# A change to a kernel

A Trainium2 kernel in Tile. Each change is traced through the code before it is run; then its result is given, and at the end why.

## The inputs

From the reference program:

~~~python
D_MODEL = 2048
BATCH = 1
SEQ = 512
DEPTH = 1
N_MIXERS = 4
PLE_DIM = 256
EPS = 1e-6
BLOCK = 128
SWA_HEADS = 32
SWA_KV_HEADS = 4
SWA_HEAD_DIM = 64
SWA_GROUP = SWA_HEADS // SWA_KV_HEADS
SWA_WIDTH = SWA_HEADS * SWA_HEAD_DIM
SWA_KV_WIDTH = SWA_KV_HEADS * SWA_HEAD_DIM
WINDOW = 128
REL_BUCKETS = 32
REL_MAX_DIST = 128
CONV_WIDTH = D_MODEL
CONV_TAPS = 3
SSM_WIDTH = D_MODEL
SSM_GROUP = 16
SSM_STATE = 64
SSM_GROUPS = SSM_WIDTH // SSM_GROUP
DT_MIN = 1e-3
DT_MAX = 1e-1
FOX_HEADS = 32
FOX_HEAD_DIM = 64
FOX_WIDTH = FOX_HEADS * FOX_HEAD_DIM
kernel_name = 'hybrid_swa_conv_s5_fox_trunk'
~~~

The reference program's inputs, by name, type and shape:

~~~text
x: float32 [1, 512, 2048]
p: float32 [1, 1, 512, 256]
norm_g: float32 [1, 2048]
final_g: float32 [2048]
rel_bias: float32 [32, 32]
swa_w_in: float32 [1, 2048, 4608]
swa_w_out: float32 [1, 2048, 2048]
swa_sinks: float32 [1, 32]
conv_w_in: float32 [0, 2048, 8192]
conv_kernel: float32 [0, 3, 2048]
conv_w_out: float32 [0, 2048, 2048]
ssm_w_in: float32 [0, 2048, 4096]
ssm_lam_re: float32 [0, 128, 64]
ssm_lam_im: float32 [0, 128, 64]
ssm_log_dt: float32 [0, 128]
ssm_b_re: float32 [0, 128, 64, 16]
ssm_b_im: float32 [0, 128, 64, 16]
ssm_c_re: float32 [0, 128, 16, 64]
ssm_c_im: float32 [0, 128, 16, 64]
ssm_d: float32 [0, 2048]
ssm_w_glu: float32 [0, 2048, 4096]
ssm_b_glu: float32 [0, 4096]
ssm_w_out: float32 [0, 2048, 2048]
fox_w_in: float32 [0, 2048, 8192]
fox_w_fg: float32 [0, 2048, 32]
fox_b_fg: float32 [0, 32]
fox_w_out: float32 [0, 2048, 2048]
ple_proj: float32 [1, 256, 2048]
ple_norm: float32 [1, 2048]
ple_gate: float32 [1, 2048, 2048]
~~~

## The kernel

This version passes the check below. Parts that the changes do not touch are left out, as marked.

~~~python
from contextlib import ExitStack
from functools import partial as partial_of
import numpy as np
import concourse.bass as bass
import concourse.tile as tile
from concourse import mybir
from concourse.masks import make_identity
from concourse._compat import with_exitstack
F32 = mybir.dt.float32
F32R = mybir.dt.float32r
AF = mybir.ActivationFunctionType
ALU = mybir.AluOpType
AX = mybir.AxisListType
PSUM = bass.MemoryType.PSUM
D = 2048
S = 512
P = 128
KC = D // P
NB = S // P
HEADS = 32
KVH = 4
HD = 64
PAIRS = HEADS // 2
TWOS = PAIRS // 2
HB = P // 2
UNITS = S // HB
BUCKETS = 32
MAX_DIST = 128
WINDOW = 128
PLE = 256
EPS = 1e-6
MASKED = -3.0e38
TOEP = 384
WARM = 34
PAD = 32
def bucket_of(dist):
    exact = BUCKETS // 2
    d = np.maximum(dist, 1).astype(np.float32)
    large = exact + (
        np.log(d / exact) / np.log(MAX_DIST / exact) * (BUCKETS - exact)
    ).astype(np.int32)
    large = np.minimum(large, BUCKETS - 1)
    return np.where(dist < exact, dist, large).astype(np.int32)
@with_exitstack
def trunk_kernel(ctx: ExitStack, tc: tile.TileContext, a: dict):
    nc = tc.nc
    def pool(name, bufs=1, **kw):
        return ctx.enter_context(tc.tile_pool(name=name, bufs=bufs, **kw))
    ctx.enter_context(tc.manual_schedule(engines={mybir.EngineType.PE, mybir.EngineType.SP}))
    const = pool("const")
    psum = pool("psum", bufs=2, space=PSUM)
    banks_s = ExitStack()
    others = {"s": banks_s.enter_context(tc.tile_pool(name="psum_s", bufs=2, space=PSUM))}
    const.tile([P, PAD], F32, name="pad")
    pn = const.tile([P, KC], F32, name="pn")
# ... lines 56 to 59 left out
    more = mid.enter_context(tc.tile_pool(name="more", bufs=KC // 2))
    def quarter(name):
        return whole.tile([P, 4, S], F32, tag="quarter", name=name)
    def bank(name, tag):
        return others.get(tag, psum).tile([P, 512], F32, tag=tag, name=name)
    WE = 1024
    class Weights:
        def __init__(self, ahead):
            self.srcs, self.ahead, self.raw, self.made = [], ahead, [], []
        def add(self, src):
            self.srcs.append(src)
        def load(self, upto):
            for i in range(len(self.raw), upto):
                self.raw.append(wpool.tile([P, WE], F32, tag="wraw", name=f"wraw{i}"))
                nc.sync.dma_start(self.raw[i], self.srcs[i])
        def _make(self, i):
            self.load(i + 1)
            raw = self.raw[i]
            hi = wpool.tile([P, WE], F32R, tag="whi", name=f"whi{i}")
            lo = wpool.tile([P, WE], F32R, tag="wlo", name=f"wlo{i}")
            nc.scalar.copy(hi, raw)
            nc.vector.tensor_sub(lo, raw, hi.bitcast(F32))
            self.made.append(tuple(t.rearrange("p (k c) -> p k c", k=8) for t in (hi, lo)))
        def get(self, i):
            while len(self.made) <= min(i + self.ahead, len(self.srcs) - 1):
                self._make(len(self.made))
            return self.made[i]
    W = Weights(ahead=2)
    def mm3(ps, sh, sl, mh, ml, first, last, more=False):
        nc.tensor.matmul(ps, sh, mh, start=first, stop=False, skip_group_check=more)
        nc.tensor.matmul(ps, sh, ml, start=False, stop=False, skip_group_check=more)
        nc.tensor.matmul(ps, sl, mh, start=False, stop=last, skip_group_check=more)
    sinkb = const.tile([P, PAIRS], F32, name="sinkb")
    ident = const.tile([P, P], F32, name="ident")
    make_identity(nc, ident)
    kvq = mid.enter_context(tc.tile_pool(name="kvq", bufs=1))
    rb = kvq.tile([P, S], F32, name="rb")
    pre = ExitStack()
    start_pool = pre.enter_context(tc.tile_pool(name="start", bufs=3))
    w0s = {0: start_pool.tile([P, 768], F32, tag="w0", name="w0_0")}
    nc.scalar.dma_start(w0s[0][:, 512:], a["w_first"][0][:, 512:])
    warm = const.tile([P, 1], F32, name="warm")
    nc.vector.memset(warm, 1.0)
    nc.scalar.activation(warm, warm, AF.Sqrt)
    ones = nc.const_aps.tensor(1.0, [P, P], mybir.dt.bfloat16)
    warm_ps = bank("warm_ps", "p")
    for _ in range(WARM):
        nc.tensor.matmul(warm_ps[:, :P], ones, ones, start=True, stop=True)
    xh, xl = [], []
    q_ps = {t: bank(f"qps{t}", "p") for t in range(2)}
    kt_ps = [bank(f"ktps{t}", "s") for t in range(2)]
    v_ps = [bank(f"vps{t}", "ttoo"[t]) for t in range(NB)]
    rstd1 = const.tile([P, NB], F32, name="rstd1")
    sclq = const.tile([P, UNITS], F32, name="sclq")
    ssq1 = const.tile([P, NB], F32, name="ssq1")
    def run(gen):
        for _ in gen:
            pass
    def rsqrt_mean(out, ssq, n, nm):
        w = out.shape[-1]
        ms = const.tile([P, w], F32, name=f"ms_{nm}")
        rt = const.tile([P, w], F32, name=f"rt_{nm}")
        y = const.tile([P, w], F32, name=f"y_{nm}")
        t = const.tile([P, w], F32, name=f"t_{nm}")
        nc.vector.tensor_scalar(ms, ssq, 1.0 / n, EPS, op0=ALU.mult, op1=ALU.add)
        nc.scalar.activation(rt, ms, AF.Sqrt)
        yield
        nc.vector.reciprocal(y, rt)
        nc.vector.tensor_mul(t, y, y)
        nc.vector.tensor_mul(t, t, ms)
        nc.vector.tensor_scalar(t, t, -0.5, 1.5, op0=ALU.mult, op1=ALU.add)
        nc.vector.tensor_mul(out, y, t)
    q_at = {int(0.5 + 3.516 * (c // 2)) - 2 + c % 2: c for c in range(2, PAIRS)}
    kinds, g = [], 0
    for m in range(2 * PAIRS - 2):
        if m in q_at:
            kinds.append(("q", q_at[m]))
        else:
            kinds.append(("g", g))
            g += 1
    for kind, c in kinds:
        for n in range(2):
            W.add(a["w_gate_in" if kind == "g" else "w_q"][c][:, n * WE : (n + 1) * WE])
    for k in range(KC):
        both = start_pool.tile([P, 2, 768], F32R, tag="w0s", name=f"w0s{k}")
        wh, wl = both[:, 0], both[:, 1]
        xg = start_pool.tile([P, S + 1], F32, tag="xr", name=f"xr{k}")
        nc.sync.dma_start(xg, a["xT"][k * P : (k + 1) * P, :])
        xr, g1 = xg[:, :S], xg[:, S:]
        w0 = w0s[0] if k == 0 else start_pool.tile([P, 768], F32, tag="w0", name=f"w0_{k}")
        cuts = [slice(512, 768), slice(0, 512)] if k == 0 else [slice(0, 768)]
        for c in cuts[-1:]:
            nc.sync.dma_start(w0[:, c], a["w_first"][k][:, c])
        room = acts if k < KC // 2 else more
        h = room.tile([P, S], F32R, tag="ah", name=f"xh{k}")
        l = room.tile([P, S], F32R, tag="al", name=f"xl{k}")
# ... lines 156 to 159 left out
        nc.vector.scalar_tensor_tensor(
            out=l, in0=xr, scalar=g1, in1=h.bitcast(F32), op0=ALU.mult, op1=ALU.subtract
        )
        for c in cuts[-1:]:
            nc.scalar.copy(wh[:, c], w0[:, c])
            nc.vector.tensor_sub(wl[:, c], w0[:, c], wh[:, c].bitcast(F32))
        xh.append(h)
        xl.append(l)
        f, e = k == 0, k == KC - 1
        qc = [slice(512 + t * P, 512 + (t + 1) * P) for t in range(2)]
        if f:
            for n, (sw, mx) in enumerate(((wh, h), (wl, h), (wh, l))):
                for t in range(2):
                    nc.tensor.matmul(q_ps[t], sw[:, qc[t]], mx, start=n == 0, stop=False)
        else:
            for t in range(2):
                mm3(q_ps[t], wh[:, qc[t]], wl[:, qc[t]], h, l, f, e)
        for t in range(2):
            c = slice(t * P, (t + 1) * P)
            mm3(kt_ps[t], wh[:, c], wl[:, c], h, l, f, e)
        for t in range(NB):
            c = slice(t * P, (t + 1) * P)
            for part in "hl" if f else "lh":
                if part == "h":
                    nc.tensor.matmul(v_ps[t], h[:, c], both[:, :, 256:512], start=f, stop=e, skip_group_check=True)
                else:
                    nc.tensor.matmul(
                        v_ps[t][:, :256], l[:, c], wh[:, 256:512], start=False, stop=False, skip_group_check=True
                    )
        if 3 <= k < 3 + NB:
            t = k - 3
            xn = quarter(f"xn{t}").rearrange("p k t -> p (k t)")
            nc.sync.dma_start(xn, a["x"][t * P : (t + 1) * P, :])
            nc.scalar.activation(xn, xn, AF.Square, accum_out=ssq1[:, t : t + 1])
        if k == 9:
            run(rsqrt_mean(rstd1, ssq1, D, "r1"))
            for e in range(2):
                for b in range(2):
                    nc.vector.tensor_scalar_mul(
                        sclq[HB * e : HB * e + HB].rearrange("p (n b) -> p n b", b=2)[:, :, b],
                        rstd1[HB * b : HB * b + HB], HD ** -0.5,
                    )
            rdram = tc.dram_tile([NB, P], F32, name="rdram")
            nc.gpsimd.dma_start(rdram.rearrange("t p -> p t"), rstd1)
            nc.gpsimd.dma_start(rb, rdram.rearrange("t p -> (t p)").partition_broadcast(P))
        if k == 10:
            for e in range(2):
                nc.sync.dma_start(sinkb[HB * e : HB * e + HB], a["sinks"][e].partition_broadcast(HB))
            nc.sync.dma_start(pn, a["ple_norm"])
    W.load(3)
    Q = {}
    def evac_q(c, ps):
        q = Q[c] = kvq.tile([P, UNITS, 2, HB], F32R, tag="q", name=f"q{c}", bufs=4)
        halves = slice(0, 64), slice(64, 128)
        for e in range(2):
            src = ps[halves[e]].rearrange("p (g q) -> p g q", q=HB)
            hi, lo = q[halves[e], :, e], q[halves[1 - e], :, e]
            nc.scalar.copy(hi, src)
            nc.vector.tensor_sub(lo, src, hi.bitcast(F32))
    for c in range(2):
        evac_q(c, q_ps[c])
    kt = [kvq.tile([P, S], F32, name=f"kt{t}") for t in range(2)]
    K = {}
    def make_key(h):
        t, e = divmod(h, 2)
        k = K[h] = kvq.tile([P, 2, S], F32R, tag="k", name=f"k{h}", bufs=2)
        same = slice(64 * e, 64 * e + 64)
        for o in (slice(0, 64), slice(64, 128)):
            nc.scalar.copy(k[o, 0], kt[t][same])
        for o in (slice(0, 64), slice(64, 128)):
            nc.vector.tensor_sub(k[o, 1], kt[t][same], k[same, 0].bitcast(F32))
    heads = lambda v: v.rearrange("p (h d) -> p h d", h=KVH)
    V = [kvq.tile([P, KVH, 2, HD], F32R, name=f"V{t}") for t in range(NB)]
    def split(dst, v):
        nc.scalar.copy(dst[:, :, 0, :], heads(v))
        nc.vector.tensor_sub(dst[:, :, 1, :], heads(v), dst[:, :, 0, :].bitcast(F32))
    nc.vector.tensor_mul(kt[0], kt_ps[0], rb)
    make_key(0)
    nc.vector.tensor_mul(kt[1], kt_ps[1], rb)
    full = quarter("values").rearrange("p k (t c) -> p (k t) c", t=2)
    values = [full[:, t] for t in range(NB)]
    for t in range(NB):
        nc.vector.tensor_scalar_mul(values[t], v_ps[t][:, :256], rstd1[:, t : t + 1])
        nc.vector.scalar_tensor_tensor(
            out=values[t], in0=v_ps[t][:, 256:], scalar=rstd1[:, t : t + 1], in1=values[t], op0=ALU.mult, op1=ALU.add
        )
    split(V[0], values[0])
    misc = quarter("misc")
    relb, tvec = misc[:HEADS, 1, :BUCKETS], misc[:HEADS, 2, :TOEP]
    nc.gpsimd.dma_start(relb, a["rel"])
    nc.gpsimd.memset(tvec, MASKED)
    exact = BUCKETS // 2
    bk = bucket_of(np.arange(WINDOW))
    nc.gpsimd.tensor_copy(tvec[:, P - 1 : P - 1 + exact], relb[:, :exact])
    for b in range(exact, BUCKETS):
        d = np.nonzero(bk == b)[0]
        if len(d):
            lo, n = P - 1 + int(d.min()), len(d)
            nc.gpsimd.tensor_copy(tvec[:, lo : lo + n], relb[:, b : b + 1].to_broadcast([HEADS, n]))
    tdram = tc.dram_tile([HEADS, TOEP], F32, name="tdram")
    nc.gpsimd.dma_start(tdram, tvec)
    pre.close()
    banks_s.close()
    spsum = mid.enter_context(tc.tile_pool(name="psum_w", bufs=1, space=PSUM))
    apool = mid.enter_context(tc.tile_pool(name="attn", bufs=1, reuse_waits="tile"))
    U, T, PT, O, gates, biases = {}, {}, {}, {}, {}, {}
    DV = apool.tile([P, NB - 1, 2, KVH * 2 * HD], F32R, name="DV")
    diffs = {}
    def make_diff(n):
        if n == 1:
            diffs["all"] = quarter("diffs").rearrange("p k t -> p (k t)")
        w = KVH * HD
        v = values[0] if n == 3 else diffs["all"][:, 3 * S + (n - 1) * w : 3 * S + n * w]
        lower, upper = slice(0, HB), slice(HB, P)
        nc.gpsimd.tensor_sub(v[lower], values[n][lower], values[n - 1][lower])
        nc.gpsimd.tensor_sub(v[upper], values[n - 1][upper], values[n][upper])
        dst = diffs["all"][:, (n - 1) * S : n * S].bitcast(F32R)
        split(dst.rearrange("p (h l d) -> p h l d", h=KVH, l=2), v)
    def spread_diff(n):
        src = diffs["all"][:, (n - 1) * S : n * S]
        for b in range(2):
            for o in range(2):
                nc.sync.dma_start(DV[HB * o : HB * o + HB, n - 1, b].bitcast(F32), src[HB * b : HB * b + HB])
    def first_chores(i):
        if i == 0:
            for n in range(1, NB):
                make_diff(n)
        if 1 <= i < NB:
            split(V[i], values[i])
            spread_diff(i)
    def load_bias(d):
        biases[d] = apool.tile([P, 2, P + HB], F32, tag="bias", name=f"bias{d}", bufs=2)
        for e in range(2):
            src = bass.AP(
                tensor=tdram.tensor, offset=tdram.offset + (4 * d + e) * TOEP + HB,
                ap=[[1, HB], [2 * TOEP, 2], [1, P + HB]],
            )
            nc.sync.dma_start(biases[d][HB * e : HB * e + HB], src)
    def scores(i):
        d, g = divmod(i, UNITS)
        odd = g % 2
        if g == 4 and d + 1 < TWOS:
            load_bias(d + 1)
        key = K[d // 2]
        first = max(g - 2, 0) * HB
        n = P if g < 2 else P + HB
        s_ps = spsum.tile([P, 2, S], F32, tag="w", name=f"s{i}")
        for u in range(2):
            st = Q[2 * d + u][:, g].rearrange("p e q -> p (e q)")
            nc.tensor.matmul(s_ps[:, u, : 2 * n], st, key[:, :, first : first + n], start=True, stop=True)
        t = apool.tile([P, 2, 4 + P + HB], F32, tag="t", name=f"t{i}", bufs=4)
        seen = t[:, :, 65:194] if odd else t[:, :, 0:129]
        pr = t[:, :, 65:193] if odd else t[:, :, 1:129]
        sink = 193 if odd else 0
        nc.gpsimd.tensor_copy(t[:, :, sink], sinkb[:, 2 * d : 2 * d + 2])
        bias = biases[d][:, :, ::-1]
        def add(out, in0, in1):
            nc.vector.scalar_tensor_tensor(
                out=out, in0=in0, scalar=sclq[:, g : g + 1], in1=in1, op0=ALU.mult, op1=ALU.add
            )
        if g < 2:
            if g == 0:
                nc.gpsimd.memset(t[:, :, 65:129], MASKED)
            n = HB * (g + 1)
            out = pr[:, :, :n]
            add(out, s_ps[:, :, :n], bias[:, :, 192 - n :])
            add(out, s_ps[:, :, P : P + n], out)
        else:
            add(t[:, :, 1:193], s_ps[:, :, :n], bias)
            add(t[:, :, 1:193], s_ps[:, :, n : 2 * n], t[:, :, 1:193])
            ends = t[:, :, 1:65], t[:, :, 129:193]
            nc.vector.tensor_max(ends[odd], ends[0], ends[1])
        sm = apool.tile([P, 24], F32, tag="sm", name=f"sm{i}", bufs=4)
        nc.vector.tensor_reduce(sm[:, 0:2], seen, axis=AX.X, op=ALU.max, negate=True)
        for u in range(2):
            su = seen[:, u, :]
            nc.scalar.activation(su, su, AF.Exp, bias=sm[:, u : u + 1], accum_out=sm[:, 2 + u : 3 + u])
        nc.vector.reciprocal(sm[:, 4:6], sm[:, 2:4])
        for u in range(2):
            nc.scalar.mul(pr[:, u], pr[:, u], sm[:, 4 + u : 5 + u])
        T[i] = pr
    def turn(i):
        d, g = divmod(i, UNITS)
        pr = T.pop(i)
        pt = bank(f"pt{i}", "t")[:, :256]
        for u in range(2):
            nc.tensor.transpose(pt[:, u * P : (u + 1) * P], pr[:, u, :], ident)
        r = apool.tile([P, 2, 256], F32R, tag="r", name=f"r{i}", bufs=2)
        nc.scalar.copy(r[:, 0], pt)
        nc.vector.tensor_sub(r[:, 1], pt, r[:, 0].bitcast(F32))
        own = None
        if g >= 2:
            own = apool.tile([P, 2, 256], F32R, tag="own", name=f"own{i}", bufs=2)
            rows = slice(0, P) if g % 2 else slice(0, HB)
            flat = lambda v: v[rows].rearrange("p l (u q) -> p (l u) q", q=HB)
            sign = -1 if g % 2 else 1
            nc.gpsimd.affine_select(
                out=flat(own), in_=flat(r).bitcast(F32), pattern=[[0, 8], [sign, HB]], compare_op=ALU.is_ge, fill=0.0,
                base=-HB - 1 if g % 2 else 0, channel_multiplier=-sign,
            )
            here, there = slice(HB, P), slice(0, HB)
            if g % 2 == 0:
                here, there = there, here
            nc.scalar.copy(own[there, 0], own[here, 1].bitcast(F32))
        PT[i] = (r, own)
    def weigh(i):
        d, g = divmod(i, UNITS)
        n, b = divmod(g, 2)
        kv = d // 2
        r, own = PT.pop(i)
        if g == 0:
            U[d] = apool.tile([P, 2, S], F32, tag="u", name=f"u{d}", bufs=3)
        if b == 0:
            O[d] = bank(f"o{i}", "o").rearrange("p (b u e q) -> p b u e q", b=2, u=2, e=2)
        ops = O[d]
        out = ops[:, b].rearrange("p u e q -> p (u e q)")
        first = V[0 if n == 0 else n - 1 + b][:, kv]
        for low in range(2):
            nc.tensor.matmul(out, first, r[:, low], start=low == 0, stop=own is None and low == 1)
        if own is not None:
            nc.tensor.matmul(
                out, DV[:, n - 1, b, kv * 2 * HD : (kv + 1) * 2 * HD], own[:, 0], start=False, stop=True
            )
        if b:
            tmp = apool.tile([P, 2, 2, HB], F32, tag="tmp", name=f"tmp{i}", bufs=1)
            dst = U[d][:, :, n * P : (n + 1) * P].rearrange("p u (b q) -> p b u q", b=2)
            for e, (o, x) in enumerate(((slice(0, 64), slice(64, 128)), (slice(64, 128), slice(0, 64)))):
                nc.scalar.copy(tmp[o], ops[x, :, :, e, :])
                nc.vector.tensor_add(dst[o], ops[o, :, :, e, :], tmp[o])
        if g == UNITS - 1:
            for c in (2 * d, 2 * d + 1):
                weighed.add(c)
                if c in open_gates:
                    due.append(c)
    weighed, open_gates, due = set(), set(), []
    ah, al = {}, {}
    def gate_value():
        c = due.pop(0)
        src = gates[c // 4][:, c % 4, :]
        nc.vector.tensor_mul(src, src, U[c // 2][:, c % 2])
    def silu(g, some):
        part = gates[g][:, some]
        nc.scalar.activation(part, part, AF.Silu)
        for c in range(4 * g + some.start, 4 * g + some.stop):
            open_gates.add(c)
            if c in weighed:
                due.append(c)
    def blk(t):
        return slice(t * P, (t + 1) * P)
    rooms = []
    ORDER_OUT, ORDER_PLE = (1, 7, 2, 6, 5, 3, 4), (2, 7, 1, 6, 5, 3, 4)
    summed, copies, adds = {}, [], []
    def block(nm, r, c, jj, m):
        return a[nm][2 * (c - 1) + jj, 4 * (r - 1) + m]
    SUMS = [("w_out", 7), ("w_out", 5), ("w_out", 6), ("ple_gate", 7), ("ple_gate", 5)]
    for nm, p in SUMS:
        for jj in range(2):
            for m in range(4):
                t = summed[nm, p, jj, m] = tc.dram_tile([P, WE], F32, name=f"{nm}_{p}_{jj}_{m}")
                first = {7: (1, 2), 5: (1, 1)}.get(p)
                copies.append((t, block(nm, *first, jj, m) if first else summed[nm, 7, jj, m]))
                adds.append((t, block(nm, *{7: (2, 2), 5: (1, 2), 6: (1, 1)}[p], jj, m)))
    SUM_STEPS = 2 * len(copies) + 6
    def sum_weights(i):
        if i % 2 == 0 and i // 2 < len(copies):
            nc.sync.dma_start(*copies[i // 2])
        elif i % 2 == 1 and 0 <= i // 2 - 3 < len(adds):
            nc.gpsimd.dma_start(*adds[i // 2 - 3], accum_op=ALU.add, max_dma_last_dim=8192)
    class Pieces:
        def __init__(self):
            self.specs, self.base, self.made, self.grown, self.due = [], {}, {}, {}, []
        def add(self, kind, srcs, key=None):
            self.specs.append((kind, srcs, key))
        def _prepare(self, i):
            kind, src, key = self.specs[i]
            if kind == "grow":
                t = self.grown[key]
                nc.gpsimd.dma_start(t, src, accum_op=ALU.add)
            else:
                if kind == "seed":
                    t = self.grown[key] = rooms[0].tile([P, WE], F32, tag="grown", name=f"grown{i}", bufs=8)
                else:
                    t = wpool.tile([P, WE], F32, tag="wraw", name=f"braw{i}")
                nc.sync.dma_start(t.rearrange("p (k c) -> p k c", k=2) if kind == "proj" else t, src)
            self.base[i] = t
        def _split(self, i):
            raw = self.base.pop(i)
            hi = wpool.tile([P, WE], F32R, tag="whi", name=f"bhi{i}")
            lo = wpool.tile([P, WE], F32R, tag="wlo", name=f"blo{i}")
            nc.scalar.copy(hi, raw)
            nc.vector.tensor_sub(lo, raw, hi.bitcast(F32))
            self.made[i] = tuple([t[:, :512], t[:, 512:]] for t in (hi, lo))
        def split_last(self, k, hi, lo):
            i = len(self.specs) - 8 + k
            raw = self.base.pop(i)
            nc.scalar.copy(hi, raw)
            nc.vector.tensor_sub(lo, raw, hi.bitcast(F32))
            self.made[i] = tuple([t[:, :512], t[:, 512:]] for t in (hi, lo))
        done = 0
        def ahead(self, i):
            last = len(self.specs) - 9
            for n in range(max(i, 0), min(i + 6, last) + 1):
                kind = self.specs[n][0]
                if n not in self.base and n >= self.done and kind != "grow" and (kind == "seed" or n <= i + 3):
                    self._prepare(n)
            while self.done <= min(i + 2, last):
                self._split(self.done)
                self.done += 1
        def get(self, i):
            self.ahead(i)
            key = self.specs[i][2]
            if key is not None:
                n = next((n for n in range(i + 1, len(self.specs)) if self.specs[n][2] == key), None)
                if n is not None:
                    self.due.append((i + 6, n))
            while self.due and self.due[0][0] <= i:
                self._prepare(self.due.pop(0)[1])
            return self.made.pop(i)
    B = Pieces()
    def add_stage(nm, order):
        at = {}
        def add_embeds(p, jj):
            if nm == "ple_gate" and p in (1, 5, 3, 4):
                j = jj + 2 * (p in (5, 3))
                B.add("proj", a["ple_proj"].rearrange("(k p) d -> p k d", p=P)[:, :, j * 512 : (j + 1) * 512])
# ... lines 485 to 504 left out
    class Forms:
        def __init__(self, quarters, nm):
            self.q, self.nm, self.made = quarters, nm, {}
        def steps(self, p):
            self.made[p] = []
            for h in range(2):
# ... lines 511 to 525 left out
                for n in range(2):
                    v = src[:, 2 * n : 2 * n + 2]
                    fh = acts.tile([P, 2, 256], F32R, tag="ah", name=f"fh{self.nm}{p}_{h}{n}")
                    fl = acts.tile([P, 2, 256], F32R, tag="al", name=f"fl{self.nm}{p}_{h}{n}")
# ... lines 530 to 541 left out
    def projections():
        for m, (kind, c) in enumerate(kinds):
            ps = bank(f"{kind}ps{c}", "p")
            for k in range(KC):
                if m == len(kinds) - 1 and k % 8 == 0:
                    B.ahead(k // 8 - 2)
                if m == len(kinds) - 1 and 2 <= k:
                    next(first_form, None)
                wh, wl = W.get(2 * m + k // 8)
                mm3(ps, wh[:, k % 8, :], wl[:, k % 8, :], xh[k], xl[k], k == 0, k == KC - 1)
                if k == KC - 1:
                    if kind == "q":
                        evac_q(c, ps)
                    else:
                        g = c // 4
                        if c % 4 == 0:
                            gates[g] = quarter(f"gate{g}")
                        nc.vector.tensor_mul(gates[g][:, c % 4, :], ps, rb)
                        if g == 3 and c % 4 >= 2:
                            silu(g, slice(0, 3) if c % 4 == 2 else slice(3, 4))
                        elif c % 4 == 3:
                            silu(g, slice(0, 4))
                yield
    proj = projections()
    during = ExitStack()
    during.enter_context(
        tc.manual_schedule(engines={getattr(mybir.EngineType, v) for v in ("PE", "SP", "Pool")})
    )
    load_bias(0)
    for _ in range(KC):
        next(proj)
    blocks = TWOS * UNITS
    left = KC * (len(kinds) - 1)
    for i in range(blocks + 3):
        if 2 <= i < blocks + 2:
            turn(i - 2)
        if 3 <= i:
            weigh(i - 3)
        if i < blocks:
            scores(i)
            first_chores(i)
            if i in (6, 20, 36):
                make_key(1 + i // 16)
        todo = left // (blocks + 2 - i) if i < blocks + 2 else 0
        left -= todo
        for n in range(todo):
            if n == 5 and due:
                gate_value()
            next(proj)
        if i < blocks:
            for n in range(i * SUM_STEPS // blocks, (i + 1) * SUM_STEPS // blocks):
                sum_weights(n)
    for _ in proj:
# ... lines 595 to 598 left out
    mid.close()
    others["s"] = pool("psum_s2", space=PSUM, bufs=2, reuse_waits="tile")
    late = pool("late", reuse_waits="tile")
    rooms.append(late)
    x1 = [late.tile([P, NB, 512], F32, name=f"x1_{j}") for j in range(4)]
    fg = late.tile([P, D], F32, name="fg")
    pTh = late.tile([P, 2, S], F32R, name="pTh")
    pTl = late.tile([P, 2, S], F32R, name="pTl")
    ssq2 = const.tile([P, NB, 4], F32, name="ssq2")
    ssq3 = const.tile([P, NB, 5], F32, name="ssq3")
    chain = {}
    def banks(p, jj, nm):
        if p in (6, 5, 3):
            return chain[jj]
        tag = ("to" if p in (7, 2) else "sp")[jj]
        ps = [bank(f"{nm}{p}_{jj}_{tb}", tag) for tb in range(2)]
        if p == 1:
            chain[jj] = ps
        return ps
    later = []
    def some_later(parts):
        for _ in range(-(-len(later) // parts)):
            later.pop(0)()
    def unit(p, jj, at, forms, todo):
        ps = banks(p, jj, forms.nm)
        f = forms.made[p]
        first = p not in (6, 5, 3)
# ... lines 626 to 635 left out
    def load_x(j):
        nc.sync.dma_start(x1[j], a["x"].rearrange("(t p) d -> p t d", p=P)[:, :, j * 512 : (j + 1) * 512])
    def partial(nm):
        return late.tile([P, 2, 2, 512], F32, tag="partial", name=nm, bufs=2)
    def squares(t, j):
        junk = late.tile([P, 512], F32, tag="junk", name=f"junk{j}_{t}", bufs=3)
        nc.scalar.activation(junk, x1[j][:, t, :], AF.Square, accum_out=ssq2[:, t, j : j + 1])
    hT = {}
    def turn(kp, th, tag):
        g = kp // 2
        if g not in hT:
            hT[g] = quarter(f"hT{g}")
        tp = bank(f"tp{kp}_{th}", tag)
        for n in range(2):
            k = 2 * kp + n
            for tb in range(2):
                src = x1[k // 4][:, 2 * th + tb, (k % 4) * P : (k % 4 + 1) * P]
                nc.tensor.transpose(tp[:, (2 * n + tb) * P : (2 * n + tb + 1) * P], src, ident)
        for n in range(2):
            k = 2 * kp + n
            nc.scalar.mul(hT[g][:, k % 4, th * 256 : th * 256 + 256], tp[:, n * 256 : n * 256 + 256], pn[:, k : k + 1])
# ... lines 657 to 664 left out
        for (j, t), sign in whither:
# ... lines 666 to 681 left out
            def todo():
                part = x_at.get((p, jj, next(calls)))
                if part is not None:
                    load_x(part)
                next(nxt, None)
                if p == 4:
                    for tag in "to":
                        if turns:
                            turn(*turns.pop(0), tag)
                    if jj:
                        next(ple_first, None)
# ... lines 693 to 705 left out
    rstd2 = const.tile([P, NB], F32, name="rstd2")
    ss2 = const.tile([P, NB], F32, name="ss2")
    pT = wpool.tile([P, WE], F32, tag="wraw", name="pT").rearrange("p (k t) -> p k t", k=2)
# ... lines 709 to 711 left out
    done = {t: 0 for t in range(NB)}
    def embed(t, w, tag, c=slice(0, 512)):
        e_ps = bank(f"e{t}_{done[t]}", tag)
        for k in range(2):
            mm3(e_ps[:, c], pTh[:, k, blk(t)], pTl[:, k, blk(t)], w[0][k][:, c], w[1][k][:, c], k == 0, k == 1)
        return e_ps
    def gated(t, j, zin, z, e_ps, c=slice(0, 512)):
        n = done[t]
        done[t] += 1
# ... lines 721 to 732 left out
    def gain(j):
        return fg[:, j * 512 : (j + 1) * 512]
    def by_gain(t, j):
        nc.vector.tensor_mul(x1[j][:, t, :], x1[j][:, t, :], gain(j))
    def store(t, j, queue=nc.sync):
        queue.dma_start(a["out"][t * P : (t + 1) * P, j * 512 : (j + 1) * 512], x1[j][:, t, :])
    def row(t, j, yn):
        xt = x1[j][:, t, :]
        nc.vector.scalar_tensor_tensor(out=xt, in0=xt, scalar=yn, in1=gain(j), op0=ALU.mult, op1=ALU.mult)
    s2, s7 = partial("s2"), partial("s7")
    turns = [(kp, 1) for kp in range(4)]
    def gate(p, jj, ps, e):
        zs = []
        for tb in range(2):
# ... lines 747 to 759 left out
            else:
                zs.append((tb, 2 + jj, ps[tb], late.tile([P, 512], F32, tag="junk", name=f"z{jj}_{tb}", bufs=3)))
        return [gated(*z, e[z[0]]) for z in zs]
    def gate_later(*v):
        later[:0] = [partial_of(run, z) for z in gate(*v)]
    spare = late.tile([P, 2 * WE], F32R, name="spare")
    rooms4 = {}
    early = {(5, 0, 3): 0, (5, 1, 2): 1, (5, 1, 3): 2, (3, 0, 1): 3, (3, 0, 3): 4, (3, 1, 0): 5, (3, 1, 2): 6}
    def split_last(k):
        if k == 0:
            B.split_last(k, spare[:, :WE], spare[:, WE:])
            return
        if k % 2:
            rooms4[(k - 1) // 2] = quarter(f"last{k}").rearrange("p k t -> p (k t)").bitcast(F32R)
        lo = late.tile([P, WE], F32R, tag="grown", name=f"low{k}", bufs=8)
        B.split_last(k, rooms4[(k - 1) // 2][:, (k - 1) % 2 * WE : ((k - 1) % 2 + 1) * WE], lo)
# ... lines 776 to 809 left out
    f = ple_forms.made[4]
    def block(jj, tb, tag, e_tag, c=slice(0, 512)):
        ps = bank(f"last{jj}_{tb}_{c.start}", tag)
        for k in range(8):
            fh, fl = f[k // 2]
            bh, bl = B.made[at_ple[4, jj] + k // 2]
            mm3(ps[:, c], fh[:, k % 2, blk(tb)], fl[:, k % 2, blk(tb)], bh[k % 2][:, c], bl[k % 2][:, c], k == 0, k == 7)
        e_ps = embed(2 + tb, w[jj], e_tag, c)
        z = s2[:, jj, tb, c]
        def opened():
            nc.vector.tensor_sub(z, ps[:, c], z)
            return gated(2 + tb, jj, z, z, e_ps, c)
        return opened
# ... lines 823 to 830 left out
    yn2 = const.tile([P, 3], F32, name="yn2")
    ssum = const.tile([P, 3], F32, name="ssum")
# ... lines 833 to 868 left out
    base, ms, rt, im, ys, nw, yn = (const.tile([P, 1], F32, name=f"{v}_3") for v in ("base", "ms", "rt", "im", "ys", "nw", "yn"))
# ... lines 870 to 883 left out
    by = late.tile([P, 512], F32, tag="junk", name="by", bufs=3)[:, :256]
# ... lines 885 to 893 left out
    def scaled(out, x):
        nc.vector.tensor_scalar(out, x, ys, nw, op0=ALU.mult, op1=ALU.mult)
# ... lines 896 to 906 left out
def laid_out(i):
    f = lambda v: np.ascontiguousarray(v)
    w = np.asarray(i["swa_w_in"])[0]
    tiles = lambda v: f(v.reshape(KC, P, -1, P).transpose(2, 1, 0, 3).reshape(-1, P, KC * P))
    quads = lambda v: f(
        np.asarray(v).reshape(8, 2, P, 4, 512).transpose(3, 0, 2, 1, 4).reshape(4, 8, P, 1024)
    )
    qw = HEADS * HD
    kvw = KVH * HD
    x = np.asarray(i["x"])[0]
    cols = lambda v: f(np.asarray(v).reshape(KC, P).T)
    return {
        "x": f(x),
        "xT": f(np.concatenate([x.T, np.asarray(i["norm_g"][0])[:, None]], axis=1)),
        "w_first": f(
            np.concatenate([w[:, qw : qw + 2 * kvw], w[:, : 2 * P]], axis=1).reshape(KC, P, 768)
        ),
        "w_q": tiles(w[:, :qw]),
        "w_gate_in": tiles(w[:, qw + 2 * kvw :]),
        "w_out": quads(np.asarray(i["swa_w_out"])[0]),
        "ple_gate": quads(np.asarray(i["ple_gate"])[0]),
        "ple_norm": cols(i["ple_norm"][0]),
        "final_g": f(i["final_g"]),
        "rel": f(np.asarray(i["rel_bias"]).T),
        "sinks": f(np.asarray(i["swa_sinks"])[0].reshape(PAIRS, 2).T),
        "pT": f(np.asarray(i["p"])[0, 0].T.reshape(2, P, S).transpose(1, 0, 2)),
        "ple_proj": f(np.asarray(i["ple_proj"])[0]),
    }
def kernel(**inputs):
    import concourse.bacc as _bacc
    from concourse.bass_utils import run_bass_kernel_spmd as _run
    nc = _bacc.Bacc("TRN2", target_bir_lowering=False, num_devices=1, dynamic_dma_scratch_size=8192)
    arrays, aps = {}, {}
    for name, v in laid_out(inputs).items():
        arrays[f"in_{name}"] = v
        aps[name] = nc.dram_tensor(f"in_{name}", v.shape, mybir.dt.from_np(v.dtype), kind="ExternalInput").ap()
    aps["out"] = nc.dram_tensor("out_0", (S, D), F32, kind="ExternalOutput").ap()
    with tile.TileContext(nc) as tc, tc.manual_schedule(engines={mybir.EngineType.PE}):
        trunk_kernel(tc, aps)
    r = _run(nc, [arrays], core_ids=[0])
    return r.results[0]["out_0"].reshape(1, S, D)
~~~

## The check

Each version is built for the chip and then run in the instruction-level simulator with its race detector on. The run must end, and the outputs must be finite and agree with the reference within bounds. A version can fail by a data race, a semaphore race, a deadlock, NaN or inf, wrong values, a read of memory that it has not written, or a refusal by the build. The simulator fills memory that was never written with NaN and refuses most reads of bytes that still belong to an earlier tile. Tile gives a tile its slot at its first write; tiles of one tag take their slots in the order in which the code first writes them, while other ready work may be reordered; a deadlock over slots is found when the kernel is built.

## Change 1, to the kernel above

~~~diff
--- before.py
+++ after.py
@@ -21,9 +21,11 @@
 KVH = 4
 HD = 64
 PAIRS = HEADS // 2
-TWOS = PAIRS // 2
+GROUP = HEADS // KVH
 HB = P // 2
-UNITS = S // HB
+QB = P // GROUP
+STEP = 2 * QB
+STEPS = S // STEP
 BUCKETS = 32
 MAX_DIST = 128
 WINDOW = 128
@@ -89,7 +91,7 @@
         nc.tensor.matmul(ps, sh, mh, start=first, stop=False, skip_group_check=more)
         nc.tensor.matmul(ps, sh, ml, start=False, stop=False, skip_group_check=more)
         nc.tensor.matmul(ps, sl, mh, start=False, stop=last, skip_group_check=more)
-    sinkb = const.tile([P, PAIRS], F32, name="sinkb")
+    sinkb = const.tile([P, KVH], F32, name="sinkb")
     ident = const.tile([P, P], F32, name="ident")
     make_identity(nc, ident)
     kvq = mid.enter_context(tc.tile_pool(name="kvq", bufs=1))
@@ -110,7 +112,6 @@
     kt_ps = [bank(f"ktps{t}", "s") for t in range(2)]
     v_ps = [bank(f"vps{t}", "ttoo"[t]) for t in range(NB)]
     rstd1 = const.tile([P, NB], F32, name="rstd1")
-    sclq = const.tile([P, UNITS], F32, name="sclq")
     ssq1 = const.tile([P, NB], F32, name="ssq1")
     def run(gen):
         for _ in gen:
@@ -129,14 +130,10 @@
         nc.vector.tensor_mul(t, t, ms)
         nc.vector.tensor_scalar(t, t, -0.5, 1.5, op0=ALU.mult, op1=ALU.add)
         nc.vector.tensor_mul(out, y, t)
-    q_at = {int(0.5 + 3.516 * (c // 2)) - 2 + c % 2: c for c in range(2, PAIRS)}
-    kinds, g = [], 0
-    for m in range(2 * PAIRS - 2):
-        if m in q_at:
-            kinds.append(("q", q_at[m]))
-        else:
-            kinds.append(("g", g))
-            g += 1
+    kinds, upto = [], {"q": 2, "g": 0}
+    for kind in "qq" + "qqqqggg" * (KVH - 1) + "ggggggg":
+        kinds.append((kind, upto[kind]))
+        upto[kind] += 1
     for kind, c in kinds:
         for n in range(2):
             W.add(a["w_gate_in" if kind == "g" else "w_q"][c][:, n * WE : (n + 1) * WE])
@@ -193,33 +190,41 @@
             nc.scalar.activation(xn, xn, AF.Square, accum_out=ssq1[:, t : t + 1])
         if k == 9:
             run(rsqrt_mean(rstd1, ssq1, D, "r1"))
-            for e in range(2):
-                for b in range(2):
-                    nc.vector.tensor_scalar_mul(
-                        sclq[HB * e : HB * e + HB].rearrange("p (n b) -> p n b", b=2)[:, :, b],
-                        rstd1[HB * b : HB * b + HB], HD ** -0.5,
-                    )
             rdram = tc.dram_tile([NB, P], F32, name="rdram")
             nc.gpsimd.dma_start(rdram.rearrange("t p -> p t"), rstd1)
             nc.gpsimd.dma_start(rb, rdram.rearrange("t p -> (t p)").partition_broadcast(P))
         if k == 10:
-            for e in range(2):
-                nc.sync.dma_start(sinkb[HB * e : HB * e + HB], a["sinks"][e].partition_broadcast(HB))
+            for h in range(GROUP):
+                nc.sync.dma_start(sinkb[QB * h : QB * h + QB], a["sinks"][h].partition_broadcast(QB))
             nc.sync.dma_start(pn, a["ple_norm"])
     W.load(3)
-    Q = {}
+    Q, raw_q = {}, {}
     def evac_q(c, ps):
-        q = Q[c] = kvq.tile([P, UNITS, 2, HB], F32R, tag="q", name=f"q{c}", bufs=4)
+        kv, u = divmod(c, 4)
+        for n in range(2):
+            if u == 0:
+                raw_q[kv, n] = kvq.tile([P, 4, S // 2], F32, tag="rawq", name=f"rawq{kv}_{n}", bufs=3)
+            here = slice(n * (S // 2), (n + 1) * (S // 2))
+            nc.vector.tensor_mul(raw_q[kv, n][:, u], ps[:, here], rb[:, here])
+    def make_q(n):
+        kv, b = divmod(n, NB)
+        q = Q[n] = kvq.tile([P, P // QB, GROUP, QB], F32R, tag="q", name=f"q{n}", bufs=2)
         halves = slice(0, 64), slice(64, 128)
+        src = raw_q[kv, b // 2][:, :, b % 2 * P : b % 2 * P + P].rearrange("p u (g q) -> p g u q", q=QB)
+        at = q.rearrange("p g (u e) q -> p g u e q", e=2)
         for e in range(2):
-            src = ps[halves[e]].rearrange("p (g q) -> p g q", q=HB)
-            hi, lo = q[halves[e], :, e], q[halves[1 - e], :, e]
-            nc.scalar.copy(hi, src)
-            nc.vector.tensor_sub(lo, src, hi.bitcast(F32))
+            nc.scalar.copy(at[halves[e], :, :, e], src[halves[e]])
+        for e in range(2):
+            hi = at[halves[e], :, :, e].bitcast(F32)
+            nc.vector.tensor_sub(at[halves[1 - e], :, :, e], src[halves[e]], hi)
     for c in range(2):
         evac_q(c, q_ps[c])
     kt = [kvq.tile([P, S], F32, name=f"kt{t}") for t in range(2)]
     K = {}
+    def scaled_key(t):
+        nc.vector.scalar_tensor_tensor(
+            out=kt[t], in0=kt_ps[t], scalar=HD ** -0.5, in1=rb, op0=ALU.mult, op1=ALU.mult
+        )
     def make_key(h):
         t, e = divmod(h, 2)
         k = K[h] = kvq.tile([P, 2, S], F32R, tag="k", name=f"k{h}", bufs=2)
@@ -233,9 +238,9 @@
     def split(dst, v):
         nc.scalar.copy(dst[:, :, 0, :], heads(v))
         nc.vector.tensor_sub(dst[:, :, 1, :], heads(v), dst[:, :, 0, :].bitcast(F32))
-    nc.vector.tensor_mul(kt[0], kt_ps[0], rb)
+    scaled_key(0)
     make_key(0)
-    nc.vector.tensor_mul(kt[1], kt_ps[1], rb)
+    scaled_key(1)
     full = quarter("values").rearrange("p k (t c) -> p (k t) c", t=2)
     values = [full[:, t] for t in range(NB)]
     for t in range(NB):
@@ -287,47 +292,58 @@
         if 1 <= i < NB:
             split(V[i], values[i])
             spread_diff(i)
-    def load_bias(d):
-        biases[d] = apool.tile([P, 2, P + HB], F32, tag="bias", name=f"bias{d}", bufs=2)
-        for e in range(2):
+    def load_bias(kv):
+        biases[kv] = apool.tile([P, P + HB], F32, tag="bias", name=f"bias{kv}", bufs=2)
+        for h in range(GROUP):
             src = bass.AP(
-                tensor=tdram.tensor, offset=tdram.offset + (4 * d + e) * TOEP + HB,
-                ap=[[1, HB], [2 * TOEP, 2], [1, P + HB]],
+                tensor=tdram.tensor, offset=tdram.offset + (GROUP * kv + h) * TOEP + HB, ap=[[1, QB], [1, P + HB]]
             )
-            nc.sync.dma_start(biases[d][HB * e : HB * e + HB], src)
+            nc.sync.dma_start(biases[kv][QB * h : QB * h + QB], src)
+    def where(i):
+        kv, j = divmod(i, STEPS)
+        g, half = divmod(j, 2)
+        return kv, j, g, 2 * half
     def scores(i):
-        d, g = divmod(i, UNITS)
+        kv, j, g, s = where(i)
         odd = g % 2
-        if g == 4 and d + 1 < TWOS:
-            load_bias(d + 1)
-        key = K[d // 2]
-        first = max(g - 2, 0) * HB
-        n = P if g < 2 else P + HB
+        if j == 8 and kv + 1 < KVH:
+            load_bias(kv + 1)
+        key = K[kv]
+        q = Q[i // 4]
         s_ps = spsum.tile([P, 2, S], F32, tag="w", name=f"s{i}")
+        n = (HB, P)[g] if g < 2 else P + QB
         for u in range(2):
-            st = Q[2 * d + u][:, g].rearrange("p e q -> p (e q)")
+            st = q[:, (2 * i + u) % (P // QB)].rearrange("p h q -> p (h q)")
+            first = 0 if g < 2 else (g - 2) * HB + (s + u) * QB
             nc.tensor.matmul(s_ps[:, u, : 2 * n], st, key[:, :, first : first + n], start=True, stop=True)
         t = apool.tile([P, 2, 4 + P + HB], F32, tag="t", name=f"t{i}", bufs=4)
         seen = t[:, :, 65:194] if odd else t[:, :, 0:129]
         pr = t[:, :, 65:193] if odd else t[:, :, 1:129]
         sink = 193 if odd else 0
-        nc.gpsimd.tensor_copy(t[:, :, sink], sinkb[:, 2 * d : 2 * d + 2])
-        bias = biases[d][:, :, ::-1]
-        def add(out, in0, in1):
-            nc.vector.scalar_tensor_tensor(
-                out=out, in0=in0, scalar=sclq[:, g : g + 1], in1=in1, op0=ALU.mult, op1=ALU.add
-            )
+        bias = biases[kv][:, ::-1]
+        nc.gpsimd.tensor_copy(t[:, :, sink], sinkb[:, kv : kv + 1].to_broadcast([P, 2]))
         if g < 2:
             if g == 0:
                 nc.gpsimd.memset(t[:, :, 65:129], MASKED)
-            n = HB * (g + 1)
             out = pr[:, :, :n]
-            add(out, s_ps[:, :, :n], bias[:, :, 192 - n :])
-            add(out, s_ps[:, :, P : P + n], out)
+            for u in range(2):
+                at = (2 - g) * HB - (s + u) * QB
+                nc.vector.tensor_add(out[:, u], s_ps[:, u, :n], bias[:, at : at + n])
+            nc.vector.tensor_add(out, s_ps[:, :, n : 2 * n], out)
         else:
-            add(t[:, :, 1:193], s_ps[:, :, :n], bias)
-            add(t[:, :, 1:193], s_ps[:, :, n : 2 * n], t[:, :, 1:193])
-            ends = t[:, :, 1:65], t[:, :, 129:193]
+            fold = HB if odd or s else 2 * QB
+            if s:
+                nc.gpsimd.memset(t[:, :, 1 : 1 + (s + 1) * QB], MASKED)
+            else:
+                nc.gpsimd.memset(t[:, 1, 1 : 1 + QB], MASKED)
+            nc.gpsimd.memset(t[:, :, 1 + s * QB + n : 1 + P + fold], MASKED)
+            w = t.shape[-1]
+            at = 1 + s * QB
+            out = t[:, 0, at : at + n]
+            out = bass.AP(tensor=out.tensor, offset=out.offset, ap=[out.ap[0], [w + QB, 2], [1, n]])
+            nc.vector.tensor_add(out, s_ps[:, :, :n], bias[:, :n].unsqueeze(1).to_broadcast([P, 2, n]))
+            nc.vector.tensor_add(out, s_ps[:, :, n : 2 * n], out)
+            ends = t[:, :, 1 : 1 + fold], t[:, :, 129 : 129 + fold]
             nc.vector.tensor_max(ends[odd], ends[0], ends[1])
         sm = apool.tile([P, 24], F32, tag="sm", name=f"sm{i}", bufs=4)
         nc.vector.tensor_reduce(sm[:, 0:2], seen, axis=AX.X, op=ALU.max, negate=True)
@@ -339,7 +355,7 @@
             nc.scalar.mul(pr[:, u], pr[:, u], sm[:, 4 + u : 5 + u])
         T[i] = pr
     def turn(i):
-        d, g = divmod(i, UNITS)
+        kv, j, g, s = where(i)
         pr = T.pop(i)
         pt = bank(f"pt{i}", "t")[:, :256]
         for u in range(2):
@@ -349,45 +365,43 @@
         nc.vector.tensor_sub(r[:, 1], pt, r[:, 0].bitcast(F32))
         own = None
         if g >= 2:
-            own = apool.tile([P, 2, 256], F32R, tag="own", name=f"own{i}", bufs=2)
-            rows = slice(0, P) if g % 2 else slice(0, HB)
-            flat = lambda v: v[rows].rearrange("p l (u q) -> p (l u) q", q=HB)
+            own = apool.tile([P, 256], F32R, tag="own", name=f"own{i}", bufs=2)
+            places = slice(0, HB), slice(HB, P)
+            here = places[g % 2]
+            cols = lambda v: v.rearrange("p (u h q) -> p u h q", u=2, q=QB)
             sign = -1 if g % 2 else 1
-            nc.gpsimd.affine_select(
-                out=flat(own), in_=flat(r).bitcast(F32), pattern=[[0, 8], [sign, HB]], compare_op=ALU.is_ge, fill=0.0,
-                base=-HB - 1 if g % 2 else 0, channel_multiplier=-sign,
-            )
-            here, there = slice(HB, P), slice(0, HB)
-            if g % 2 == 0:
-                here, there = there, here
-            nc.scalar.copy(own[there, 0], own[here, 1].bitcast(F32))
+            for low in range(2):
+                nc.gpsimd.affine_select(
+                    out=cols(own[places[g % 2 ^ low]]), in_=cols(r[here, low].bitcast(F32)),
+                    pattern=[[sign * QB, 2], [0, GROUP], [sign, QB]], compare_op=ALU.is_ge, fill=0.0,
+                    base=sign * s * QB - g % 2, channel_multiplier=-sign,
+                )
         PT[i] = (r, own)
     def weigh(i):
-        d, g = divmod(i, UNITS)
+        kv, j, g, s = where(i)
         n, b = divmod(g, 2)
-        kv = d // 2
         r, own = PT.pop(i)
-        if g == 0:
-            U[d] = apool.tile([P, 2, S], F32, tag="u", name=f"u{d}", bufs=3)
-        if b == 0:
-            O[d] = bank(f"o{i}", "o").rearrange("p (b u e q) -> p b u e q", b=2, u=2, e=2)
-        ops = O[d]
-        out = ops[:, b].rearrange("p u e q -> p (u e q)")
+        if j == 0:
+            U[kv] = apool.tile([P, 4, S], F32, tag="u", name=f"u{kv}", bufs=2)
+        if j % 2 == 0:
+            O[kv] = bank(f"o{i}", "o").rearrange("p (g u e q) -> p g u e q", u=4, e=2, q=QB)
+        ops = O[kv]
+        out = ops[:, s : s + 2].rearrange("p g u e q -> p (g u e q)")
         first = V[0 if n == 0 else n - 1 + b][:, kv]
         for low in range(2):
             nc.tensor.matmul(out, first, r[:, low], start=low == 0, stop=own is None and low == 1)
         if own is not None:
             nc.tensor.matmul(
-                out, DV[:, n - 1, b, kv * 2 * HD : (kv + 1) * 2 * HD], own[:, 0], start=False, stop=True
+                out, DV[:, n - 1, b, kv * 2 * HD : (kv + 1) * 2 * HD], own, start=False, stop=True
             )
-        if b:
-            tmp = apool.tile([P, 2, 2, HB], F32, tag="tmp", name=f"tmp{i}", bufs=1)
-            dst = U[d][:, :, n * P : (n + 1) * P].rearrange("p u (b q) -> p b u q", b=2)
+        if s:
+            tmp = apool.tile([P, 4, 4, QB], F32, tag="tmp", name=f"tmp{i}", bufs=1)
+            dst = U[kv][:, :, g * HB : (g + 1) * HB].rearrange("p u (g q) -> p g u q", q=QB)
             for e, (o, x) in enumerate(((slice(0, 64), slice(64, 128)), (slice(64, 128), slice(0, 64)))):
                 nc.scalar.copy(tmp[o], ops[x, :, :, e, :])
                 nc.vector.tensor_add(dst[o], ops[o, :, :, e, :], tmp[o])
-        if g == UNITS - 1:
-            for c in (2 * d, 2 * d + 1):
+        if j == STEPS - 1:
+            for c in range(4 * kv, 4 * kv + 4):
                 weighed.add(c)
                 if c in open_gates:
                     due.append(c)
@@ -396,7 +410,7 @@
     def gate_value():
         c = due.pop(0)
         src = gates[c // 4][:, c % 4, :]
-        nc.vector.tensor_mul(src, src, U[c // 2][:, c % 2])
+        nc.vector.tensor_mul(src, src, U[c // 4][:, c % 4])
     def silu(g, some):
         part = gates[g][:, some]
         nc.scalar.activation(part, part, AF.Silu)
@@ -568,10 +582,11 @@
         tc.manual_schedule(engines={getattr(mybir.EngineType, v) for v in ("PE", "SP", "Pool")})
     )
     load_bias(0)
-    for _ in range(KC):
+    for _ in range(2 * KC):
         next(proj)
-    blocks = TWOS * UNITS
-    left = KC * (len(kinds) - 1)
+    make_q(0)
+    blocks = KVH * STEPS
+    left = KC * (len(kinds) - 2)
     for i in range(blocks + 3):
         if 2 <= i < blocks + 2:
             turn(i - 2)
@@ -580,6 +595,8 @@
         if i < blocks:
             scores(i)
             first_chores(i)
+            if i % 4 == 1 and i + 4 < blocks:
+                make_q(i // 4 + 1)
             if i in (6, 20, 36):
                 make_key(1 + i // 16)
         todo = left // (blocks + 2 - i) if i < blocks + 2 else 0
@@ -928,14 +945,14 @@
         "ple_norm": cols(i["ple_norm"][0]),
         "final_g": f(i["final_g"]),
         "rel": f(np.asarray(i["rel_bias"]).T),
-        "sinks": f(np.asarray(i["swa_sinks"])[0].reshape(PAIRS, 2).T),
+        "sinks": f(np.asarray(i["swa_sinks"])[0].reshape(KVH, GROUP).T),
         "pT": f(np.asarray(i["p"])[0, 0].T.reshape(2, P, S).transpose(1, 0, 2)),
         "ple_proj": f(np.asarray(i["ple_proj"])[0]),
     }
 def kernel(**inputs):
     import concourse.bacc as _bacc
     from concourse.bass_utils import run_bass_kernel_spmd as _run
-    nc = _bacc.Bacc("TRN2", target_bir_lowering=False, num_devices=1, dynamic_dma_scratch_size=8192)
+    nc = _bacc.Bacc("TRN2", target_bir_lowering=False, num_devices=1, dynamic_dma_scratch_size=4096)
     arrays, aps = {}, {}
     for name, v in laid_out(inputs).items():
         arrays[f"in_{name}"] = v
~~~

### Trace

1. Hunks in order.
- Constants: `GROUP`=8, `QB`=16, `STEP`=32, `STEPS`=16.
- `sinkb` becomes [128,4]; `sclq` and its writes go.
- `kinds` becomes "qq"+3×"qqqqggg"+7 g: q2..q15, g0..g15, 30 entries.
- Sinks: eight broadcast DMAs of 16 partitions each.
- `evac_q` writes tag "rawq" ([128,4,256] F32, bufs=3); new `make_q` writes tag "q" ([128,8,8,16], bufs=2).
- `scaled_key` puts HD^-0.5 into `kt`.
- `load_bias`: [128,192], eight DMAs; new `where`.
- `scores`: new key windows, memsets of `t`, a hand-built pattern, `fold`.
- `turn`: `own` [128,256], two `affine_select`.
- `weigh`: `U` [128,4,512] bufs=2, new views of `O`, `tmp`, `dst`.
- `gate_value` index; prologue of 32 steps and `make_q(0)`; `make_q` at i%4==1.
- Host `sinks` layout; DMA scratch 8192 to 4096.

2. Does `make_q` read `raw_q` before it is written? `left` = 16×28 = 448. `todo` = 448//66 = 6 at i=0. With 6 per trip, `left` = 448−6i and the divisor is 66−i; 7 needs 448−6i ≥ 462−7i, so i ≥ 14. Steps done after trip i: 6(i+1) up to i=13 (84), then 84+7(i−13), ending at 448 at i=65. Entry m ends at step 16(m−1). q4..q7 are m=2..5 and end at 64, in trip 10. `make_q(4)` comes at i=13, after 78 steps. q8..q11 are m=9..12 and end at 176 (trip 27: 182); `make_q(8)` is at i=29. q12..q15 are m=16..19 and end at 288 (trip 43: 294); `make_q(12)` is at i=45. `make_q(0)` follows the 32 steps for q2 and q3. All four u are written each time.

3. Do three "rawq" slots form a cycle? (0,0), (0,1), (1,0) take the three slots. (1,1) is first written in `evac_q(4)` at step 16, trip 2. It needs (0,0), last read by `make_q(1)` at i=1. `make_q(1)` takes the second "q" slot, so it is free to run. (2,0) and (2,1) are first written at q8, step 128 (trip 20: 133). They need (0,1), read last by `make_q(3)` at i=9, and (1,0), read last by `make_q(5)` at i=17. (3,0) and (3,1) come at step 240, trip 36; (1,1) is freed at i=25 and (2,0) by `make_q(9)` at i=33. Each release precedes the claim.

4. Slots of "q": `make_q(n+1)` at i=4n+1 needs Q[n−1], last read by `scores(4n−1)`. `scores(i)` uses Q[i//4] at index (2i+u)%8; i=5 gives Q[1], indices 2 and 3, queries 160..191. `where(5)` gives g=2, s=2, so 128+32=160. These agree.

5. Slots of "u" and gates. U[2] is first written in `weigh(33)` at trip 36 and needs U[0]. g3 is m=13, ends at 192 (trip 29), and `silu` fills `due` with 0..3, drained at n==5 in trips 29/30 to 33. U[3] is written at trip 52 and needs U[1]: g7 is m=21, ends at 320 (trip 47: 322), drained by trip 51. `weigh` precedes the drain within a trip, so the margin is one trip at most, but it holds. The size of the "quarter" pool is in left-out lines.

6. Are all read bytes of `t` written? g=0: n=64, columns 1..64 added, 65..128 masked. g=1: 65..192 added, 193 sink. For g≥2, n=144. Row u is written at 1+(s+u)·16, through the step `w + QB` = 212, an element step inside the partition row of 392; the last element is 33+212+143 = 388.
- s=0: u=0 covers 1..144, u=1 covers 17..160, with 1..16 masked. The tail memset starts at 145 and ends at 160 (even, fold 32) or 192 (odd).
- s=2: memset 1..48, then adds 33..176 and 49..192; tail 177..192.
The memsets precede the adds and, where they overlap them, do so as tracked writes. `seen` and `ends` stay inside written columns.

7. Bias values. `biases[p,c]` = `tvec[64+q+c]`; reversed, position c' holds distance 128+q−c'. For g≥2 the key is (g−2)·64+(s+u)·16+c' and the query g·64+(s+u)·16+q, so the distance matches. For g<2, c' = (2−g)·64−(s+u)·16+col gives the distance query−col; `at` runs 80..128 with n=64 and 16..64 with n=128, so at+n ≤ 192. The DMA reads up to 64+15+191 = 270 < 384. The last key read is 5·64+48+144 = 512. The first add sums with −3e38 once, the second adds a finite score, so no overflow. 2n = 288 fits one bank per u.

8. Fold. With q64 = (s+u)·16+q, old keys are valid for col > q64 and new keys for col ≤ q64. For even g with s=0, q64 ≤ 31, so fold=32 suffices.

9. `affine_select` values. Even g: 16s+16u+q−p ≥ 0 keeps p ≤ q64, the new keys; `DV[..,0]` is values[n]−values[n−1] on the lower half, as needed. Odd g: the input starts at partition 64; −16s−1−16u−q+ch ≥ 0 keeps ch > q64, the old keys, provided ch counts from the operand's start. The old code used all 128 rows with base −65 and never exercised this. The Trainium skill does not say how the channel is counted. If it were absolute, outputs starting at 64 would select wrongly.

10. `affine_select` partitions. With `low`=1 the output `own[places[g % 2 ^ low]]` is the opposite half from the input `r[here, low]`; the removed `nc.scalar.copy` did that move on ScalarE. The Trainium skill, "GPSIMD Engine Reference", states that each core works on its own 16 partitions in ordinary compute, yet also that the engine moves data across partitions. It gives no refusal rule for this instruction. Starts are 0 and 64, and both halves of `own` get written. `fill` and the F32R output are unchanged. This remains an open risk of refusal.

11. `weigh`. `O` has 512 = 4·4·2·16 columns. Stationary columns h=2u+e match `cols` and head 8kv+2u+e. j even opens columns 0..255, j odd 256..511 with its own start; the first group has stopped, and the Trainium skill, "PSUM — Partial Sum Buffer", states that the start clears bits only, so data stays. `dst` puts head e in half e of pair u, matching `U[c // 4][:, c % 4]`.

12. New operands. `make_q`'s `tensor_sub` has both SBUF inputs starting on `halves[e]`; APs have three free dims. `evac_q` and `scaled_key` each take one PSUM input. `rb` is written at k==9, before them. Both q and k now carry rstd once, and k the scale once. `sinks[h][kv]` is head 8kv+h.

13. Space. kvq: "q" 16→8 KiB, "rawq" +12 KiB, net +4. attn: "u" 12→16, "bias" 3→1.5, "own" 4→2, net +0.5 KiB. Scratch gives back 4 KiB. Net growth is about 0.5 KiB; the total cannot be formed, since `wpool`, `whole` and `acts` are left out. The effect of the smaller scratch on the GpSimd `rdram` scatter is not stated in the Trainium skill.

14. Weighing. No index, slot or coverage fault follows from the printed lines. Open risks, in order met: a build refusal for space or for the half-crossing `affine_select`, then wrong values from channel counting. The riskiest access is that `affine_select`; `base=sign * s * QB - g % 2` closes it under operand-relative channels. The forecast is a pass, with moderate confidence.

Verdict before the run: it passes the check (chance of passing: 60 in 100).

### Result

The version passed the check.

## Why change 1 passed

A near version read memory that it had not written, or went out of bounds:

~~~text
RuntimeError: Attempt to read data for sbuf tensor rawq1_0_1236 (id: 167) accessed memory that's partially uninitialized
~~~

From that version to this one:

~~~diff
--- before.py
+++ after.py
@@ -132,5 +132,5 @@
         nc.vector.tensor_mul(out, y, t)
     kinds, upto = [], {"q": 2, "g": 0}
-    for kind in "qq" + "gqqqqgg" * (KVH - 1) + "ggggggg":
+    for kind in "qq" + "qqqqggg" * (KVH - 1) + "ggggggg":
         kinds.append((kind, upto[kind]))
         upto[kind] += 1
~~~

The deciding place is the order of `evac_q` and `make_q`. `make_q(4)` reads all four u slices of `raw_q[1, 0]`, so q4..q7 must be evacuated earlier in program order. The rule comes from the code and the message: a read placed before its write finds unwritten bytes.

After the prologue, `todo` is 6 for trips 0..13 and 7 afterwards, and entry m of `kinds` ends at step 16(m−1). `make_q` precedes its trip's projection steps, so `make_q(4)` (i=13), `make_q(8)` (i=29) and `make_q(12)` (i=45) see 78, 189 and 301 steps done.

With `"qqqqggg"`, q7, q11 and q15 are m=5, 12 and 19, ending at 64, 176 and 288. The margins are 14, 13 and 13 steps.

The near version's `"gqqqqgg"` moves each one entry later: 80, 192 and 304. At `make_q(4)`, q7 is two steps short, so `raw_q[1, 0][:, 3]` is unwritten while slices 0..2 are filled. This matches "rawq1_0 ... partially uninitialized"; the first read of it in program order is the first `nc.scalar.copy` in `make_q`, though the message names no instruction. By the count, `make_q(8)` and `make_q(12)` would also come three steps early (not run).

The pass settles nothing about the half-crossing `affine_select` on a chip (not run).

The trace in hindsight. Step 2 decided it: q7 ends at 64 and `make_q(4)` comes after 78 steps. Step 14 nevertheless named `affine_select` as riskiest.

Step 5 miscounts. "trips 29/30 to 33" is 29 to 32, since step 192 falls at n=2 of trip 29. The second drain ends at trip 50, as step 320 falls at n=4 of trip 47. So "one trip at most" is false: the gaps are two trips (50 to 52) and four (32 to 36).

The result settles space and build acceptance, and, for the simulator only, the smaller scratch and operand-relative channel counting. Steps 5 and 13 rested on left-out pools; step 9 assumed its channel rule.

To carry over. When a consumer reads a tile filled by several paced producer steps, count the steps done at each consumer call against the step at which its last producer ends. Recount after any reordering of the producer list.
